# A change to a kernel

A Trainium2 kernel in raw Bass. Each change is traced through the code before it is run; then its result is given, and at the end why.

## The inputs

From the reference program:

~~~python
D_MODEL = 1024
BATCH = 1
SEQ = 256
DEPTH = 1
N_BRANCH = 4
BRANCH_W = D_MODEL // 2
DN_HEADS = 4
DN_DK = BRANCH_W // DN_HEADS
DN_DV = BRANCH_W // DN_HEADS
DN_CHUNK = 64
CONV_W = 4
GM_GROUPS = 4
GM_CH = BRANCH_W // GM_GROUPS
GM_CHUNK = 128
SW_HEADS = 8
SW_KV_HEADS = 2
SW_HD = BRANCH_W // SW_HEADS
SW_WINDOW = 128
SW_BLOCK = 128
MEM_LEN = 256
XM_HEADS = 4
XM_HD = BRANCH_W // XM_HEADS
EPS = 1e-6
NEG_INF = -1e30
IN_SPLITS = [
    3 * BRANCH_W,
    BRANCH_W,
    DN_HEADS,
    DN_HEADS,
    2 * BRANCH_W,
    BRANCH_W,
    SW_HEADS * SW_HD,
    SW_KV_HEADS * SW_HD,
    SW_KV_HEADS * SW_HD,
    BRANCH_W,
    XM_HEADS * XM_HD,
    BRANCH_W,
    N_BRANCH * D_MODEL,
]
D_IN = sum(IN_SPLITS)
DEPTH_2 = 2
N_MIXERS = 2
RMS_EPS = 1e-6
FFN_HIDDEN = 2816
Q_BLOCK = 128
NEG = -1e30
MLA_HEADS = 16
MLA_Q_LORA = 384
MLA_KV_LORA = 256
MLA_NOPE = 64
MLA_ROPE = 32
MLA_V = 64
ROPE_THETA = 10000.0
NSA_HEADS = 16
NSA_GROUPS = 4
NSA_QK = 64
NSA_V = 64
def setup_inputs(seed=0):
    out = dict(first_inputs(seed))
    for name, value in second_inputs(seed + 1).items():
        if name != "x":
            out[name + "_2"] = value
    return out
def setup_inputs(seed=0):
    import zlib
    import numpy as np
    out = dict(_drawn_inputs(seed))
    spreads = {}
    factors = {'norm_mem': 5.956,
     'sinks': 6.086,
     'ffn_norm_a_2': 8.0,
     'mix_norm_2': 8.0,
     'ffn_norm_b_2': 8.0,
     'final_norm_2': 32.648,
     'mla_q_norm_2': 8.0,
     'mla_kv_norm_2': 8.0,
     'nsa_cmp_pos_k_2': 22.44,
     'nsa_cmp_pos_v_2': 30.912,
     'rel_bias_2': 4.884}
    for name, (base, spread) in spreads.items():
        noise = np.random.default_rng([zlib.crc32(name.encode()), seed]).standard_normal(out[name].shape)
        drawn = base * np.exp(spread * noise) if base else spread * noise
        out[name] = __import__('jax').numpy.asarray(drawn.astype(out[name].dtype))
    for name, factor in factors.items():
        out[name] = (out[name] * factor).astype(out[name].dtype)
    return out
~~~

## The kernel

This version passes the check below. Parts that the changes do not touch are left out, as marked.

~~~python
import numpy as np
from contextlib import ExitStack
import concourse.bass as bass
from concourse import mybir
F32 = mybir.dt.float32
F32R = mybir.dt.float32r
ALU = mybir.AluOpType
ACT = mybir.ActivationFunctionType
AX = mybir.AxisListType
P = 128
S = 256
TT = S // P
D = 1024
# ... lines 14 to 22 left out
NBR = 4
# ... lines 24 to 36 left out
def plan():
# ... lines 38 to 41 left out
    t += ["ba"] + [f"dn{j}" for j in range(6)]
# ... lines 43 to 61 left out
NARROW_ONLY = {f"{n}{j}" for n in ("xmq", "swq", "gmu", "gmz") for j in range(2)} | {f"dn{j}" for j in range(6)} \
# ... lines 63 to 122 left out
def lay_out(a):
# ... lines 124 to 154 left out
    for j in range(6):
        put(f"dn{j}", cols(w_in, o_qkv + CW * j))
    for n in range(NBR):
# ... lines 158 to 168 left out
        for i in range(FT):
            put(f"f{f}g{i}", cols(g, CW * i))
            put(f"f{f}u{i}", cols(u, CW * i))
            put(f"f{f}d{i}", cols(d[CW * i:CW * (i + 1)], 0, D))
    put("mlain0", cols(win_m, 0))
    put("mlain1", cols(win_m, CW))
    rope = win_m[:, 640:672]
    last = np.concatenate([win_m[:, 512:640], np.zeros((D, 64), np.float32), rope, rope[:, 16:],
                           rope[:, :16]], axis=1)
    put("mlain2", cols(last, 0))
    q = wuq.reshape(MLA_QL, MLA_H, MLA_N + MLA_R)
    nope, rope = (np.ascontiguousarray(v).reshape(MLA_QL, -1) for v in (q[:, :, :MLA_N], q[:, :, MLA_N:]))
    put("uq0", cols(rope.reshape(MLA_QL, 4, 4, MLA_R).transpose(0, 2, 1, 3).reshape(MLA_QL, 512), 0, 512))
    for j in range(2):
        put(f"uq{j + 1}", cols(nope, 512 * j, 512))
    kv = wukv.reshape(MLA_KVL, MLA_H, 2, 64)
    put("uk", cols(np.ascontiguousarray(kv[:, :, 0]).reshape(MLA_KVL, D), 0, D))
    put("uv", cols(np.ascontiguousarray(kv[:, :, 1]).reshape(MLA_KVL, D), 0, D))
    for n, name in enumerate(("nkc", "nvc", "nks", "nvs", "nkw", "nvw")):
        put(name, cols(win_n, D + CW * n))
    put("ng", narrow(win_n, 2560, 3 * NSA_H))
    vec = np.zeros((P, NVEC), np.float32)
    for name, v in (("pre", a["norm_pre"][0]), ("mem", a["norm_mem"][0]), ("fa0", a["ffn_norm_a_2"][0]),
                    ("fa1", a["ffn_norm_a_2"][1]), ("mx0", a["mix_norm_2"][0]), ("mx1", a["mix_norm_2"][1]),
                    ("fb0", a["ffn_norm_b_2"][0]), ("fb1", a["ffn_norm_b_2"][1]),
                    ("qn", a["mla_q_norm_2"][0]), ("kvn", a["mla_kv_norm_2"][0]),
                    ("conv", a["conv_w"][0])):
        v = v.reshape(-1, P).T
        vec[:, VEC[name]:VEC[name] + v.shape[1]] = v
    row = np.zeros((P, NROW), np.float32)
    for name, v in (("onorm", a["dn_norm"][0]), ("gmn", a["gm_norm"][0]), ("bs", a["spatial_b"][0].reshape(-1)),
                    ("dtb", np.tile(a["dt_bias"][0], TT)), ("alog", np.tile(a["a_log"][0], TT)),
                    ("sink", a["sinks"][0])):
        row[:, ROW[name]:ROW[name] + v.shape[0]] = v[None, :]
    con, level, hot = constants()
    con[:, CON["gains"]:CON["gains"] + NVEC] = vec
    tok = lambda v: v[0].reshape(TT, P, D).transpose(1, 0, 2)
    blk = lambda w: w[0].reshape(CMP_L // 2, P, P).transpose(1, 0, 2).reshape(P, TW)
    pos = lambda p: p[0].reshape(CMP_L // 2, P).T
    tbl = np.full((BUCKETS + 1, NSA_H), NEG, np.float32)
    tbl[:BUCKETS] = a["rel_bias_2"]
    arrays = {
        "stream": stream, "x": tok(a["x"]), "mem": tok(a["mem"]),
        "first": np.concatenate([a["mem"][0].T.reshape(KC, P, S).transpose(1, 0, 2).reshape(P, 4, 2 * S),
                                 stream[0].reshape(P, 4, TW // 4)], axis=2), "row": row, "con": con,
        "level": level, "hot": hot,
        "spatial": a["spatial_w"][0].transpose(1, 0, 2), "bucket_bias": tbl,
        "post": np.broadcast_to(a["norm_post"][0], (P, D)),
        "final": np.broadcast_to(a["final_norm_2"], (P, D)),
        "w1": np.stack([blk(a["nsa_cmp_w1_k_2"]), blk(a["nsa_cmp_w1_v_2"])], axis=1),
        "w2": np.stack([a["nsa_cmp_w2_k_2"][0], a["nsa_cmp_w2_v_2"][0]], axis=1),
        "pos": np.stack([pos(a["nsa_cmp_pos_k_2"]), pos(a["nsa_cmp_pos_v_2"])], axis=1),
    }
    return {k: np.ascontiguousarray(v, dtype=np.float32) for k, v in arrays.items()}
def build(nc, A, out):
    ctx = ExitStack()
    with ctx:
        def sb(name, shape, dt=F32):
            return ctx.enter_context(nc.sbuf_tensor(name, shape, dt))
        def sem(name):
            return ctx.enter_context(nc.semaphore(name))
        raw = [sb(f"raw{i}", [P, TW]) for i in range(SLOTS)]
        high = [sb(f"high{i}", [P, TW + 32], F32R) for i in range(SLOTS)]
        low = [sb(f"low{i}", [P, TW + 32], F32R) for i in range(SLOTS)]
        x = sb("x", [P, TT, D])
        xs = sb("xs", [P, TT, D])
        nt = sb("nt", [P, 2, KC, S], F32R)
        nth, ntl = nt[:, 0], nt[:, 1]
        row = sb("row", [P, NROW])
        con = sb("con", [P, NCON])
        vec = con[:, CON["gains"]:CON["gains"] + NVEC]
        small = sb("small", [P, 960])
        SCR = 14336
        with nc.sbuf_tensor("scr_a", [P, 2048], F32), nc.sbuf_tensor("nt_y", [P, 2, KC, S], F32R) as nt_y, \
                nc.sbuf_tensor("scr_b", [P, 3072], F32), nc.sbuf_tensor("nt_m", [P, 2, KC, S], F32R) as nt_m:
            pass
        with nc.sbuf_tensor("scr_c", [P, 7456], F32), nc.sbuf_tensor("sw_keys", [P, 1024], F32R) as sw_keys, \
                nc.sbuf_tensor("sw_queries", [P, 2048], F32R) as sw_queries:
            pass
        with nc.sbuf_tensor("scr_d", [P, 2048], F32), nc.sbuf_tensor("ns_queries", [P, 4096], F32R) as ns_queries, \
# ... lines 249 to 257 stand in the diff
        hth = sb("hth", [P, 2, S], F32R)
        htl = sb("htl", [P, 2, S], F32R)
        sb("rest_of_line", [P, 8])
        late = sb("late", [P, 7168])
        ps = [ctx.enter_context(nc.psum_tensor(f"ps{i}", [P, 512], F32)) for i in range(4)]
        gate_ps = ctx.enter_context(nc.psum_tensor("ps4", [P, 1024], F32))
        up_ps = ctx.enter_context(nc.psum_tensor("ps6", [P, 1024], F32))
        ps += [b[:, 512 * i:512 * i + 512] for b in (gate_ps, up_ps) for i in range(2)]
        line = nc.dram_tensor("bias_by_distance", (NSA_H, 2 * S), F32).ap()
        def carve(memory, sizes, base=0):
            got, at = {}, base
            for name, size in sizes:
                got[name] = memory[:, at:at + size]
                at += size
            assert at <= memory.shape[1], (at, sizes)
            return got
        def c_(name, w):
            return con[:, CON[name]:CON[name] + w]
        ident, upto, ones = (c_(n, P) for n in ("ident", "upto", "ones"))
        causal, window = c_("causal", 256), c_("window", 256)
        used_small = [0]
        def tiny(w):
            used_small[0] += w
            assert used_small[0] <= 960
            return small[:, used_small[0] - w:used_small[0]]
        def r3(ap, a):
            return ap.rearrange("p (a b) -> p a b", a=a)
        def vcol(name, c):
            return vec[:, VEC[name] + c:VEC[name] + c + 1]
        def rowof(name, w):
            return row[:, ROW[name]:ROW[name] + w]
        at_buf = carve(scr, [("s", 1024), ("p", 1024)])
        at_s = [at_buf["s"][:, 0:512], at_buf["s"][:, 512:1024], xs[:, 0, 0:512]]
        at_p = [at_buf["p"][:, 512 * i:512 * i + 512] for i in range(2)]
        xm = carve(scr, [("k", 1024), ("v", 1040), ("q", 1024), ("z", 1024), ("y", 1024)], 2048)
        sw = carve(scr, [("v", 272), ("k", 1024), ("q", 2048), ("z", 1024), ("y", 1024)], 7184)
        gm = carve(scr, [("u", 1024), ("z", 1024), ("v", 1024), ("w", 512), ("wt", 512), ("sq", 1024)], 2048)
        dn = carve(scr, [("cin", 3120), ("cact", 3072), ("tok", 3072), ("kb", 1024), ("rw", 512),
                         ("kt", 1024), ("qt", 1024), ("qgt", 512), ("kd", 512)])
        mg = carve(scr, [("sg", 2048), ("prod", 2048), ("m", 2048), ("o", 2048), ("post", 1024)])
        ff = carve(scr, [("sg", 512), ("h", 512), ("g", 512), ("u", 512)])
        ml = carve(scr, [("buf", 2048), ("q", 4096), ("k", 4096), ("y", 2048), ("v1", 1040)])
        mlc = carve(late, [("rot", 512), ("kr", 512)], 1280)
# ... lines 301 to 308 stand in the diff
        nl["xv"] = nl["y"][:, 0:1280]
        ns.update(carve(nl["w1"], [("kw", 2048), ("vs", 528), ("vw", 528), ("new", 512)]))
        nt_ = carve(late, [("hot", 512), ("tbl", 16)], 2304)
        nt_["line"] = nt_["hot"]
        sems = {}
        def s_(name):
            if name not in sems:
                sems[name] = ctx.enter_context(nc.semaphore(name))
            return sems[name]
        raw_here = [s_(f"raw_here{i}") for i in range(SLOTS)]
        w_high, w_low, w_used = s_("w_high"), s_("w_low"), s_("w_used")
        bank_done = [s_("bank_done0"), s_("bank_done1")]
        def val(base, i):
            return base if i is None else i[0] * i[1] + base
        def by(i, step):
            return None if i is None else (i, step)
        def high_of(t, c=slice(0, TW)):
            at = 32 * ((t % SLOTS + (PLAN[t] in NARROW_ONLY)) % 2)
            return high[t % SLOTS][:, at + c.start:at + c.stop]
        def low_of(t, c=slice(0, TW)):
            at = 32 * ((SLOTS + t % SLOTS + (PLAN[t] in NARROW_ONLY or PLAN[t] in GATE_AND_UP)) % 2)
            return low[t % SLOTS][:, at + c.start:at + c.stop]
        def few_columns(tile):
            chunks = tile[:, 0:KC * P].rearrange("p (k w) -> p k w", k=KC)
            return chunks[:, :, 0:P // 2], chunks[:, :, P // 2:P]
        def split_high(act, t, i=None):
            act.wait_ge(raw_here[t % SLOTS], val(16 * (t // SLOTS + 1), by(i, 16)))
            if t >= SLOTS:
                act.wait_ge(w_used, val(t - SLOTS + 1, by(i, SLOTS)))
            if i is None and PLAN[t] == "ng":
                nc.scalar.activation(few_columns(high_of(t))[0], few_columns(raw[t % SLOTS])[0], ACT.Copy).then_inc(w_high, 1)
                return
            n = TW if i is not None else USED.get(PLAN[t], TW)
            nc.scalar.activation(high_of(t, slice(0, n)), raw[t % SLOTS][:, 0:n], ACT.Copy).then_inc(w_high, 1)
        def split_low(dve, t, i=None):
            dve.wait_ge(w_high, val(t + 1, by(i, SLOTS)))
            if i is None and PLAN[t] == "ng":
                rounded, rest = few_columns(high_of(t))
                nc.vector.tensor_tensor(rest, few_columns(raw[t % SLOTS])[0], rounded.bitcast(F32),
                                        ALU.subtract).then_inc(w_low, 1)
                return
            n = TW if i is not None else USED.get(PLAN[t], TW)
            nc.vector.tensor_tensor(low_of(t, slice(0, n)), raw[t % SLOTS][:, 0:n],
                                    high_of(t, slice(0, n)).bitcast(F32), ALU.subtract).then_inc(w_low, 1)
        def split_low_half(dve, t, half):
            if half == 0:
                dve.wait_ge(w_high, t + 1)
            c = slice(TW // 2 * half, TW // 2 * half + TW // 2)
            ins = nc.vector.tensor_tensor(low_of(t, c), raw[t % SLOTS][:, c], high_of(t, c).bitcast(F32),
                                          ALU.subtract)
            if half:
                ins.then_inc(w_low, 1)
        def plain_free(name):
            return UNIT[name] // 2
        def bank_of(name):
            return 4 + UNIT[name] % 2
        class Chain:
            def __init__(self, eng, name):
                self.eng, self.sem, self.n = eng, s_(name), 0
            def mark(self, ins):
                ins.then_inc(self.sem, 1)
                self.n += 1
            def link(self, ins):
                self.mark(ins)
                self.eng.wait_ge(self.sem, self.n)
            def join(self):
                self.eng.wait_ge(self.sem, self.n)
        as3 = lambda ap, n: ap.rearrange("p (t c) -> p t c", t=n)
        NTM, NTY = (nt_m[:, 0], nt_m[:, 1]), (nt_y[:, 0], nt_y[:, 1])
        TURNS = {
            "pre": (xs, 8, "pre", nth, ntl),
            "ym": (as3(xm["y"], TT), 4, None, yth[:, 0], ytl[:, 0]),
            "yc": (as3(sw["y"], TT), 4, None, yth[:, 2], ytl[:, 2]),
            "ya": (as3(dn["kt"], TT), 4, None, yth[:, 3], ytl[:, 3]),
            "merged": (as3(mg["m"], TT), 8, None) + NTM,
            "mly": (as3(ml["y"], TT), 8, None) + NTY,
            "nsy": (as3(nl["y"], TT), 8, None) + NTY,
        }
        turn_at, n_ = {}, 0
        for name, spec in TURNS.items():
# ... lines 389 to 449 left out
        opening = r3(late[:, 0:KC * S + TW], PARTS)
# ... lines 451 to 619 left out
        def pe_plain(pe, name, kind, after=None, acts=NT_):
# ... lines 621 to 813 left out
        def pe_units(pe, first, n, lead, ready, fill=None, y=None):
# ... lines 815 to 891 left out
        def act_units(act, first, n, lead, sinks=False, y=None, splits=(), behind={}):
# ... lines 893 to 965 left out
        def dve_units(dve, ch, first, n, evac, lead, sinks=False, y=None, weigh=None, splits=()):
# ... lines 967 to 1031 left out
        d_bat = dn["kb"][0:2 * DN_H, 0:S]
        n_gt = ns["gt"][0:3 * NSA_H]
        cin = dn["cin"][:, 0:3108].rearrange("p (c t) -> p c t", c=12)
        cact = dn["cact"].rearrange("p (c t) -> p c t", c=12)
        tok = dn["tok"].rearrange("p (t c d) -> p t c d", t=TT, c=12)
        d_T, d_TT, d_P = (dn["cin"][:, 1024 * n:1024 * n + 1024] for n in range(3))
        d_E, d_Es, d_Lm = (dn["cact"][:, 1024 * n:1024 * n + 1024] for n in range(3))
        d_L, d_A = dn["kb"], dn["qt"]
        d_Lms = [d_Lm, d_Es]
        d_u, d_wt, d_S, d_vn = (dn["cact"][:, a:b] for a, b in ((0, 1024), (1024, 1536), (1536, 2048),
                                                              (2048, 2560)))
        d_qg = dn["cin"][:, 2048:2560]
        d_kbt = xs[:, 0, :]
        d_level = xs[:, 1, 0:LEVELS * P].rearrange("p (l i) -> p l i", l=LEVELS)
        d_sz = late[:, 6144:7168]
# ... lines 1047 to 1050 left out
        (dn_conv, dn_act, dn_turn, dn_tok, dn_sum, dn_ready, dn_fm, dn_fa, dn_fd, dn_absz,
         dn_exps, dn_g, dn_gcs, dn_gcd, dn_egs, dn_diff, dn_ed, dn_kk, dn_la, dn_lm, dn_p, dn_pc, dn_y,
         dn_t, dn_u, dn_uc, dn_wc, dn_o0, dn_sc, dn_vnd, dn_osum, dn_out,
         dn_level, dn_tap0, dn_bas, dn_back, dn_side, dn_gcr) = (
            s_("dn_" + n) for n in ("conv", "act", "turn", "tok", "sum", "ready", "fm", "fa", "fd",
# ... lines 1056 to 1061 left out
        kn_ = lambda t: [tok[:, t, 4 + h, :] for h in range(DN_H)]
        qn_ = lambda t: [tok[:, t, h, :] for h in range(DN_H)]
        DN_TURNS = [
            (kn_(0), dn["kt"][:, 0:512], 0), (kn_(1), dn["kt"][:, 512:1024], 1),
            (qn_(0), dn["qt"][:, 0:512], 2), (qn_(1), dn["qt"][:, 512:1024], 3),
            ([pair(dn["kb"], h) for h in range(4)], d_kbt[:, 0:512], FREE),
            ([pair(dn["kb"], 4 + h) for h in range(4)], d_kbt[:, 512:1024], 7),
            ([pair(d_qg, h) for h in range(4)], dn["qgt"], 0),
# ... lines 1070 to 1324 left out
                gate_norm(n0 + 2, i)
                split_low(dve, tb + 8, i)
                up_sum(n0 + 2, i)
                hidden(n0 + 2, i)
                split_low(dve, tb + 9, i)
                rest(n0 + 2, i)
            te, ne = tb + 3 * FT - 4, n0 + FT - 1
            split_low(dve, te + 2)
            gate_sum(ne)
            gate_norm(ne)
            split_low(dve, te + 3)
            up_sum(ne)
            hidden(ne)
            dve.wait_ge(ff_hhigh, ne + 1)
            nc.vector.tensor_tensor(htl_last, r3(ff["h"], 2), hth_last.bitcast(F32), ALU.subtract).then_inc(ff_hlow, 1)
            split_low(dve, te + 4)
            for q in range(3):
                update(q)
                if follow and q == 1:
                    split_low_half(dve, tb + 3 * FT + 1, 0)
                if q in tail:
                    tail[q]()
            if follow:
                dve_late_turn(dve, follow, range(0, 2))
            update(3)
            if follow:
                dve_late_turn(dve, follow, range(2, 4))
                split_low_half(dve, tb + 3 * FT + 1, 1)
                dve_late_turn(dve, follow, range(4, KC))
            if not follow and tb + 3 * FT + 1 < NT:
                split_low(dve, tb + 3 * FT + 1)
        mg_sig, mg_mul, mg_add, mg_post = (s_("mg_" + n) for n in ("sig", "mul", "add", "post"))
        MB = TILE[f"gate{BRANCH[1]}00"] - 6
        OUT_BANKS = (4, 5, 6, 7)
        def merged_turned(half, t):
            return turn_at["merged"] + 2 * half + t + 1
        def pe_merged_turn(pe, half, t):
            pe.wait_ge(mg_add, 4 * (NBR - 2) + 2 * half + t + 1)
            if half:
                pe.wait_ge(turn_low, merged_turned(0, t))
            for c in range(4):
                last = nc.tensor.transpose(pair(ps[2 + t], c), pair(mg["m"], 8 * half + 4 * t + c), ident)
            last.then_inc(turned, 1)
        def act_merged(act, half, t):
            act.wait_ge(turned, merged_turned(half, t))
            nc.scalar.activation(NTM[0][:, 4 * half:4 * half + 4, P * t:P * t + P], r3(ps[2 + t], 4), ACT.Copy)\
                .then_inc(turn_high, 1)
        def dve_merged(dve, half, t):
            to = (slice(None), slice(4 * half, 4 * half + 4), slice(P * t, P * t + P))
            dve.wait_ge(turn_high, merged_turned(half, t))
            nc.vector.tensor_tensor(NTM[1][to], r3(ps[2 + t], 4), NTM[0][to].bitcast(F32), ALU.subtract)\
                .then_inc(turn_low, 1)
        def pe_out(pe, j, t):
            w, k0 = slot(TILE[f"out{j}"], 4, 512), 4 * (j % 2)
            weights_here(pe, TILE[f"out{j}"])
            if j < 2:
                pe.wait_ge(turn_low, merged_turned(j, t))
            for k in range(4):
                last = split_product(ps[OUT_BANKS[2 * (j // 2) + t]][:, :], [a[:, k0 + k, P * t:P * t + P] for a in NTM],
                                     [v[:, k, :] for v in w], k0 + k == 0, k0 + k == KC - 1)
            return last
        def half_contraction(out_, t, g, tt):
            w = slot(t, 4, 512)
            for k in range(4):
                last = split_product(out_, [a[:, 4 * g + k, P * tt:P * tt + P] for a in NT_], [v[:, k, :] for v in w],
                                     g + k == 0, g == 1 and k == 3)
            return last
        def pe_merge_gates(pe, n, half):
            for g in range(2):
                t = MB + 6 * n + 3 * half + g
                weights_here(pe, t)
                for tt in range(TT):
                    if g == 0:
                        pe.wait_ge(mg_sig, 4 * n + 2 * half + tt - 1)
                    last = half_contraction(ps[4 + tt][:, :], t, g, tt)
                last.then_inc(w_used, 1)
        def pe_merge_up(pe, n, half):
            t = MB + 6 * n + 3 * half + 2
            weights_here(pe, t)
            for tt in range(TT):
# ... lines 1405 to 1411 stand in the diff
            for tt, b in enumerate(FIRST_GATE_BANKS):
                last = half_contraction(ps[b][:, :], t, g, tt)
            last.then_inc(w_used, 1)
        def pe_first_up(pe, half, tt):
            t = TILE[FIRST_UP[half]]
            weights_here(pe, t)
            last = by_token(ps[FIRST_UP_BANKS[half][tt]][:, :], slot(t, 4, 512), 0, 512, (yth[:, 0], ytl[:, 0]), 4, tt)
            if tt:
                last.then_inc(w_used, 1)
        def act_first_gates(act, half):
            act.wait_ge(w_used, TILE[FIRST[half][1]] + 1)
            for tt, b in enumerate(FIRST_GATE_BANKS):
                nc.scalar.activation(first[half][:, 512 * tt:512 * tt + 512], ps[b][:, :], ACT.Sigmoid)\
                    .then_inc(mg_sig, 1)
        def dve_first_up(dve, half):
            dve.wait_ge(w_used, TILE[FIRST_UP[half]] + 1)
            for tt, b in enumerate(FIRST_UP_BANKS[half]):
                dve.wait_ge(mg_sig, 2 * half + tt + 1)
                c = slice(512 * tt, 512 * tt + 512)
                nc.vector.tensor_tensor(first[half][:, c], ps[b][:, :], first[half][:, c], ALU.mult)\
                    .then_inc(mg_mul, 1)
        def act_merge_half(act, n, half, turned_before=False):
            t = MB + 6 * n + 3 * half
            split_high(act, t + 2)
            split_high(act, t + 3)
            act.wait_ge(w_used, t + 2)
            for tt in range(TT):
                act.wait_ge(mg_mul, 4 * (n - 1) + 2 * half + tt + 1)
                c = slice(1024 * half + 512 * tt, 1024 * half + 512 * tt + 512)
                nc.scalar.activation(mg["sg"][:, c], ps[4 + tt][:, :], ACT.Sigmoid).then_inc(mg_sig, 1)
            if turned_before:
                for tt in range(TT):
                    act_merged(act, 0, tt)
            split_high(act, t + 4)
        def dve_merge_half(dve, n, half, turned_before=False):
            t = MB + 6 * n + 3 * half
            split_low(dve, t + 2)
            split_low(dve, t + 3)
            if turned_before:
                for tt in range(TT):
                    dve_merged(dve, 0, tt)
            split_low(dve, t + 4)
            dve.wait_ge(w_used, t + 3)
            for tt in range(TT):
                q = 4 * n + 2 * half + tt
                c = slice(1024 * half + 512 * tt, 1024 * half + 512 * tt + 512)
                dve.wait_ge(mg_sig, q + 1)
                if n > 1:
                    dve.wait_ge(mg_add, 4 * (n - 2) + 2 * half + tt + 1)
                nc.vector.tensor_tensor(mg["prod"][:, c], ps[tt][:, :], mg["sg"][:, c], ALU.mult).then_inc(mg_mul, 1)
                dve.wait_ge(mg_mul, q + 1)
                old = mg["m"][:, c] if n > 1 else first[half][:, 512 * tt:512 * tt + 512]
                nc.vector.tensor_tensor(mg["m"][:, c], old, mg["prod"][:, c], ALU.add).then_inc(mg_add, 1)
        (ml_chigh, ml_sum, ml_ms, ml_rs, ml_spread, ml_rows, ml_kvm, ml_kvhigh, ml_kvlow, ml_kr,
         ml_krd, ml_qrd, ml_q, ml_qa, ml_qd, ml_ka, ml_kd, ml_va, ml_vd, ml_v) = (
            s_("ml_" + n) for n in ("chigh", "sum", "ms", "rs", "spread", "rows", "kvm", "kvhigh",
                                    "kvlow", "kr", "krd", "qrd", "q", "qa", "qd", "ka", "kd", "va", "vd", "v"))
        def uq_here(eng, j, b):
            if b:
                eng.wait_ge(w_used, TILE[f"uq{j}"] + 1)
            else:
                eng.wait_ge(ml_q, j + 1)
        def uk_here(eng, b):
            if b == 3:
                eng.wait_ge(w_used, TILE["uk"] + 1)
            else:
                eng.wait_ge(ml_q, 3 + b + 1)
        m_e, m_ms, m_rs = tiny(TT), tiny(4), tiny(4)
        m_sq, m_kv, m_kvn = r3(mlb["sq"], 5), r3(mls["kv"], 2), r3(mls["kvn"], 2)
        m_rows = mlb["rows"]
        MLA_SCALE = (MLA_N + MLA_R) ** -0.5
        mq, mk_ = r3(ml["q"], MLA_H), r3(ml["k"], MLA_H)
        mrot = r3(mlc["rot"], 2)
        cos_, sin_ = c_("cos", S), c_("sin", S)
        (ns_w1, ns_tbl, ns_line, ns_linec, ns_lined, ns_bias, ns_hid, ns_kc, ns_cmpd, ns_vc,
         ns_cs, ns_cm, ns_ce, ns_posed, ns_ct, ns_ctc, ns_co, ns_cy, ns_pos, ns_gt, ns_gate) = (
            s_("ns_" + n) for n in ("w1", "tbl", "line", "linec", "lined", "bias", "hid", "kc",
                                    "cmpd", "vc", "cs", "cm", "ce", "posed", "ct", "ctc", "co", "cy",
                                    "pos", "gt", "gate"))
        n_gate = tiny(TT * 48)
# ... lines 1492 to 1650 left out
        def _(act):
# ... lines 1652 to 1750 left out
            nc.scalar.activation(yth[:, 1], r3(gm["sq"], 4), ACT.Copy).then_inc(gm_high, 1)
# ... lines 1752 to 1755 left out
            for j in range(6):
                name = f"dn{j}"
# ... lines 1758 to 1778 left out
            for c in range(2 * DN_H):
                last = nc.scalar.activation(dn["cin"][:, 1024 + P * c:1024 + P * c + P], tok[:, 1, c, :], ACT.Square,
# ... lines 1781 to 1860 left out
            for j in range(3):
# ... lines 1862 to 1864 left out
                for c in (2 * j, 2 * j + 1):
                    src = bank[:, S * (c % 2):S * (c % 2) + S]
                    if c < 3:
                        nc.scalar.activation(ch_[:, c, :], src, ACT.Copy, scale=vcol("qn", c))
# ... lines 1869 to 1876 left out
            for j in (1, 2):
                if j == 2:
                    act.wait_ge(ml_kvm, 1)
                    nc.scalar.activation(ch_[:, 3:5, :], m_kvn, ACT.Copy).then_inc(ml_kvhigh, 1)
# ... lines 1881 to 1969 left out
        def _(dve):
# ... lines 1971 to 2071 left out
            nc.vector.tensor_tensor(ytl[:, 1], r3(gm["sq"], 4), yth[:, 1].bitcast(F32), ALU.subtract)\
# ... lines 2073 to 2075 left out
            for j in range(6):
                name = f"dn{j}"
# ... lines 2078 to 2104 left out
            for j in range(6):
                dve.wait_ge(dn_turn, j + 1)
                nc.vector.tensor_copy(tok[:, :, 2 * j:2 * j + 2, :],
# ... lines 2108 to 2112 left out
            sqb = dn["cin"][:, 0:2048].rearrange("p (t c d) -> p t c d", t=TT, c=2 * DN_H)
            ch.link(nc.vector.tensor_tensor(sqb[:, 0], tok[:, 0, 0:8, :], tok[:, 0, 0:8, :], ALU.mult))
# ... lines 2115 to 2125 left out
            for t in range(TT):
                ch.mark(nc.vector.tensor_tensor(tok[:, t, 0:8, :], tok[:, t, 0:8, :], bc(d_rs[:, 8 * t:8 * t + 8], P),
                                                ALU.mult))
            ch.join()
            kb = heads(dn["kb"])
            for t in range(TT):
                ch.mark(nc.vector.tensor_tensor(kb[:, t], tok[:, t, 4:8, :], bc(d_beta[:, 4 * t:4 * t + 4], P),
# ... lines 2133 to 2135 left out
            nc.vector.tensor_tensor(r3(dn["rw"], 4), kb[:, 1], bc(d_egc[:, 4:8], P), ALU.mult)
            nc.vector.tensor_tensor(r3(dn["kd"], 4), tok[:, 0, 4:8, :], bc(d_ekd[:, 0:4], P), ALU.mult)
            nc.vector.tensor_tensor(r3(d_qg, 4), tok[:, 1, 0:4, :], bc(d_egc[:, 4:8], P), ALU.mult)\
# ... lines 2139 to 2175 left out
            for l in range(1, LEVELS):
                if 2 < l + 1 < LEVELS - 1:
                    mask_level(l + 1)
                if l == 2:
                    for t in range(TT):
                        ch.mark(nc.vector.tensor_tensor(tok[:, t, 8:12, :], tok[:, t, 8:12, :],
# ... lines 2182 to 2208 left out
            o = dn["kt"]
# ... lines 2210 to 2256 left out
            for j in range(2):
# ... lines 2258 to 2260 left out
                for c in range(2 * j, min(2 * j + 2, 3)):
                    src = ps[bank_of(name)][:, S * (c % 2):S * (c % 2) + S]
                    last = nc.vector.scalar_tensor_tensor(out=cl_[:, c, :], in0=src, scalar=vcol("qn", c),
                                                          in1=ch_[:, c, :].bitcast(F32), op0=ALU.mult,
# ... lines 2265 to 2293 left out
            for j in (1, 2):
                if j == 2:
# ... lines 2296 to 2300 left out
                    nc.vector.tensor_tensor(cl_[:, 3:5, :], m_kvn, ch_[:, 3:5, :].bitcast(F32), ALU.subtract)\
# ... lines 2302 to 2468 left out
        def _(pe):
# ... lines 2470 to 2577 left out
            for j in range(6):
                pe_plain(pe, f"dn{j}", "F")
# ... lines 2580 to 2623 left out
            for rhs, first_pair, bank, from_act, from_dve in ((dn["qt"], 0, 3, 2, 2), (d_kbt, 0, 1, 3, 2),
                                                              (d_kbt, 4, 2, 3, 3), (dn["qt"], 4, FREE, 3, 3)):
                pe.wait_ge(dn_fa, from_act)
                pe.wait_ge(dn_fd, from_dve)
                for n in range(first_pair, first_pair + 4):
                    last = nc.tensor.matmul(pair(ps[bank], n % 4), pair(dn["kt"], n), pair(rhs, n),
# ... lines 2630 to 2710 left out
            for n in range(PAIRS):
                last = nc.tensor.matmul(pair(ps[n // 4], n % 4), pair(d_TT, n), tok[:, n // 4, 8 + n % 4, :],
                                        start=True, stop=True)
            last.then_inc(dn_u, 1)
            for h in range(DN_H):
                last = nc.tensor.matmul(pair(ps[2], h), pair(dn["rw"], h), pair(d_TT, 4 + h), start=True, stop=True)
# ... lines 2717 to 2723 left out
            for h in range(DN_H):
                last = nc.tensor.matmul(pair(ps[6], h), pair(dn["kd"], h), pair(d_u, h), start=True, stop=True)
# ... lines 2726 to 2734 left out
            for h in range(DN_H):
                nc.tensor.matmul(pair(ps[0], h), pair(dn["qgt"], h), pair(d_S, h), start=True, stop=False,
# ... lines 2737 to 2759 left out
            pe.wait_ge(mg_sig, 4 * NBR)
# ... lines 2761 to 2766 left out
            pe.wait_ge(mg_mul, 4 * NBR)
# ... lines 2768 to 2786 left out
            C_ = (ch_, cl_)
# ... lines 2788 to 2949 left out
~~~

## The check

Each version is built for the chip and then run in the instruction-level simulator with its race detector on. The run must end, and the outputs must be finite and agree with the reference within bounds. A version can fail by a data race, a semaphore race, a deadlock, NaN or inf, wrong values, a read of memory that it has not written, or a refusal by the build. The simulator fills memory that was never written with NaN and refuses most reads of bytes that still belong to an earlier tile.

## Change 1, to the kernel above

~~~diff
--- before.py
+++ after.py
@@ -249,9 +249,10 @@
                 nc.sbuf_tensor("ns_keys", [P, 2048], F32R) as ns_keys:
             pass
         scr = sb("scr", [P, SCR])
-        with nc.sbuf_tensor("half_line", [P, 8], F32), \
-                nc.sbuf_tensor("yth", [P, NBR, 4, S], F32R) as yth, \
-                nc.sbuf_tensor("ytl", [P, NBR, 4, S], F32R) as ytl:
+        with nc.sbuf_tensor("yth", [P, NBR, 4, S], F32R) as yth, nc.sbuf_tensor("ytl", [P, NBR, 4, S], F32R) as ytl:
+            pass
+        with nc.sbuf_tensor("before_latents", [P, 1032], F32), nc.sbuf_tensor("latents_high", [P, 5, S], F32R) as ch_, \
+                nc.sbuf_tensor("between_latents", [P, 1792], F32), nc.sbuf_tensor("latents_low", [P, 5, S], F32R) as cl_:
             pass
         with nc.sbuf_tensor("before_late", [P, 1032], F32), nc.sbuf_tensor("ns_window", [P, 2048], F32R) as ns_window:
             pass
@@ -301,8 +302,6 @@
         ml_turned = [r3(ml["y"][:, 1024 * n:1024 * n + 1024], 4) for n in range(2)]
         mls = carve(late, [("kv", 512), ("kvn", 512), ("diag", 512), ("v0", 1040)], 4352)
         mlb = carve(scr, [("sq", 1280), ("rows", 512)])
-        ch_ = yth.rearrange("p n k s -> p (n k) s")[:, 4:9]
-        cl_ = ytl.rearrange("p n k s -> p (n k) s")[:, 0:5]
         ns = carve(scr, [("q", 2048), ("qs", 4096), ("ks", 2048), ("bias", 4096), ("xk", 1280),
                          ("gt", 256)])
         nl = carve(late, [("w1", 4096), ("y", 2048), ("vc", 1024)])
@@ -1405,7 +1404,7 @@
                 pe.wait_ge(mg_mul, 4 * n + 2 * half + tt - 1)
                 last = by_token(ps[tt][:, :], slot(t, 4, 512), 0, 512, (yth[:, n], ytl[:, n]), 4, tt)
             last.then_inc(w_used, 1)
-        first = [late[:, 2048:3072], dn["tok"][:, 0:1024]]
+        first = [late[:, 2040:3064], dn["tok"][:, 0:1024]]
         def pe_first_gate(pe, half, g):
             t = TILE[FIRST[half][g]]
             weights_here(pe, t)
~~~

### Trace

1. The hunks, in diff order.
   - Hunk 1 removes `half_line` (8 words), so `yth` and `ytl` start directly after `scr`. It adds placed tensors `ch_` and `cl_`, behind fillers of 1032 and 1792 words.
   - Hunk 2 removes the two views that made `ch_` and `cl_` from `yth` and `ytl`.
   - Hunk 3 moves `first[0]` from `late[:, 2048:3072]` to `late[:, 2040:3064]`. No semaphore, wait or PSUM bank changes.

2. Addresses, in words from the end of `scr`. Each `with` block closes at once, so the next one starts at 0 again. `hth` is 0..512, `htl` 512..1024, `rest_of_line` 1024..1032, and `late` 1032..8200.
   - Before, `yth` was 8..4104 and `ytl` 4104..8200.
   - Now `yth` is 0..4096 and `ytl` 4096..8192, which still ends inside `late`. No lasting tensor grows.

3. The same in `late` words, where each branch takes 1024.
   - `yth[:, 0]` is -1032..-8, `[:, 1]` -8..1016, `[:, 2]` 1016..2040, `[:, 3]` 2040..3064.
   - `ytl[:, 0]` is 3064..4088, `[:, 1]` 4088..5112, `[:, 2]` 5112..6136, `[:, 3]` 6136..7160.

4. Do the latents move? Before, chunks 4:9 of `yth` began at 8 + 4·256 = 1032 and ended at 2312. The new `ch_` starts behind 1032 filler words and also holds 5·256 = 1280, so it spans 1032..2312. Old `cl_` was 4104..5384. The new one starts at 1032 + 1280 + 1792 = 4104 and ends at 5384. In `late` they are 0..1280 and 3072..4352. They meet `mlc` at 1280 and `mls` at 4352 without overlap, so every MLA access keeps its bytes.

5. Are the new operands legal? Both keep shape [P, 5, S] and dtype F32R. The printed users index them first: `ch_[:, c, :]`, `cl_[:, c, :]`, `ch_[:, 3:5, :]`, `cl_[:, 3:5, :]`, and `C_ = (ch_, cl_)` hands on the pair. Bitcasts follow an index. Starts are multiples of 4 bytes, which meets the Trainium skill's SBUF rule of element alignment.

6. Does `first[0]` hit a live operand? ACT writes it in `act_first_gates`: tt=0 takes 2040..2552, tt=1 takes 2552..3064. Meanwhile `pe_first_up` reads `yth[:, 0]`, ending at -8, and `ytl[:, 0]`, starting at 3064. The end is exclusive, so 3064 is not shared. `yth[:, 2]` ends at 2040, where `first[0]` begins. Left at 2048..3072, it would have struck the first 8 words of `ytl[:, 0]`; hunk 3 closes that.

7. `first[0]` against `yth[:, 3]`: both were 2048..3072 and both are now 2040..3064. The read `old = ... first[half][:, 512 * tt:512 * tt + 512]` at n=1 and the "ya" turn share the same set of bytes as before, so any wait between them covers the same accesses. The second list entry, in `dn["tok"]`, is unchanged.

8. `d_sz = late[:, 6144:7168]` did not move, though `ytl[:, 3]` did. Does it damage `yc`? `ytl[:, 2]` ends at 6136, leaving 8 words clear. With `ytl[:, 3]` the overlap is 6144..7160. The "ya" turn takes its source from `dn["kt"]`, where `o = dn["kt"]` holds the result. The lines that use `d_sz` and set its waits are left out. The shifted range adds only 6136..6144, outside `d_sz`, so the shift creates no new conflict with that buffer.

9. `yth[:, 1]` now starts on `rest_of_line`, which has no name bound to it. `yth[:, 0]` covers exactly `hth` and `htl`. Before, it covered all but their first 8 words. Could an FFN hidden value still be live there? The printed branch products read `yth` in the merge, whereas `hth` and `htl` belong to the FFNs of the second part. Their placement waits are left out, and nothing printed puts an FFN write among the branches.

10. The early `opening` occupies `late` from 0. Its second part ends at 3072 if TW is 4096, so `ytl[:, 0]` now touches that part's last 8 words. The "ym" values need the memory norm and the whole attention, which consume `opening` first. Later, NSA `w1` at 0..4096 now reaches 8 words into `ytl[:, 1]`. It also covers `ch_` and `cl_`, whose MLA reads come after the merge.

11. Weighing: the shift is uniform, the fixed latent views are rebuilt on their old bytes, and the one exact neighbour in need of moving was moved. The riskiest new access is the `first[0]` write beside `ytl[:, 0]`, closed by `late[:, 2040:3064]`. What remains is an unseen fixed `late` slice in an omitted line. The forecast is a pass.

Verdict before the run: it passes the check (chance of passing: 90 in 100).

### Result

The version passed the check. It also gave the right result on a Trainium2 chip.

## Why change 1 passed

A near version failed with a data race:

~~~text
RaceCondition: Single-core race (core 0)
READ(ytl) without proper synchronization with prior op WRITE(late) which is Activation instruction #173, but this READ is only synchronized with Activation instructions through #163.
Prior Instruction I-680 : ACT Activation out=[dt.float32@late_set+2560:[[7168, 128], [1, 512]]] in=[dt.float32@ps6_set:[[1024, 128], [1, 512]], 0, 1, 0] func=ActivationFunctionType.Sigmoid  update:S[mg_sig]++1
[cut]
~~~

From that version to this one:

~~~diff
--- before.py
+++ after.py
@@ -1405,5 +1405,5 @@
                 last = by_token(ps[tt][:, :], slot(t, 4, 512), 0, 512, (yth[:, n], ytl[:, n]), 4, tt)
             last.then_inc(w_used, 1)
-        first = [late[:, 2048:3072], dn["tok"][:, 0:1024]]
+        first = [late[:, 2040:3064], dn["tok"][:, 0:1024]]
         def pe_first_gate(pe, half, g):
             t = TILE[FIRST[half][g]]
~~~

The place most easily broken is the upper edge of `first[0]`. With `late` starting 1032 words after `scr`, removing `half_line` moves `ytl[:, 0]` from 3072 to 4096 - 1032 = 3064 in `late` words. The edited line ends `first[0]` at that same 3064.

The near version kept `late[:, 2048:3072]`. The message names a Sigmoid write at `late_set+2560` of 512 words, which is 2560..3072, the tt=1 half written by `act_first_gates`. It shares 3064..3072 with `ytl[:, 0]`. The racing read is of `ytl`, likely the matmuls of `pe_first_up`. They wait for their weights in the printed code, with no wait on `mg_sig`, and the message says the read is synchronized only through Activation #163, not #173. In the kernel before the change, `half_line` put `ytl[:, 0]` at 3072, the exclusive end of `first[0]`, so distance protected it and no wait was needed.

The latents stay put: `ch_` at 0..1280 and `cl_` at 3072..4352 of `late`, as before. The deciding rule, that overlapping bytes need a wait between engines when one of them writes, comes from the message and the architecture page on unsynchronized engines; the addresses come from the code.

The trace in hindsight. Step 6 decided it, naming the 8 words that the near version's message confirms.

Step 10 is false in two places. "if TW is 4096": the `w1` carve of 4096 holds two blocks of TW, so TW is 2048. `opening` is 8·256 + 2048 = 4096 words and, with four parts, its second ends at 2048; 3072 ends the third. "It also covers `ch_` and `cl_`": `w1` ends at 4096, while `cl_` runs to 4352, so its last 256 words lie under `nl["y"]`.

Steps 8, 9 and 10 rested on left-out waits for `d_sz`, the FFN placement and the order of the `w1` load. The simulator pass settles those doubts for the checker, and the chip run gave the right result.

To carry over. When removing padding shifts an overlaid tensor, recompute the edges of every fixed slice beside it in the same units, and check that each slice which met the tensor exactly on the side it moves toward, with no wait between them, has moved by the same amount.
